# A change to a kernel

A Trainium2 kernel in Tile for eight cores. Each change is traced through the code before it is run; then its result is given, and at the end why.

## The inputs

From the reference program:

~~~python
D_MODEL = 1024
BATCH = 1
SEQ = 512
DEPTH = 1
CHUNK = 64
Q_BLOCK = 128
EPS = 1e-6
MLA_HEADS = 8
MLA_NOPE = 64
MLA_ROPE = 32
MLA_V = 64
MLA_Q_RANK = 384
MLA_KV_RANK = 256
ROPE_BASE = 10000.0
MLA_WIDTH = MLA_HEADS * MLA_V
DSA_HEADS = 8
DSA_HEAD_DIM = 64
DSA_WIDTH = DSA_HEADS * DSA_HEAD_DIM
IDX_HEADS = 8
IDX_DIM = 32
TOPK_MAX = 256
REL_BUCKETS = 32
REL_MAX_DIST = 128
IN_SPLITS = (MLA_Q_RANK, MLA_KV_RANK, MLA_ROPE, MLA_WIDTH,
             DSA_WIDTH, DSA_WIDTH, DSA_WIDTH, DSA_WIDTH,
             IDX_HEADS * IDX_DIM, IDX_DIM, IDX_HEADS,
             D_MODEL, D_MODEL)
IN_TOTAL = sum(IN_SPLITS)
kernel_name = 'hybrid_mla_dsa_gated_parallel'
_drawn_inputs = setup_float32
def setup_float32(seed: int = 0) -> dict:
    key = jax.random.key(0)
    ks = jax.random.split(key, 13)
    def dense(k, shape):
        return jax.random.normal(k, shape, jnp.float32) * shape[-2] ** -0.5
    def gain(k, shape):
        return 1.0 + 0.05 * jax.random.normal(k, shape, jnp.float32)
    return {
        'x': jax.random.normal(ks[0], (BATCH, SEQ, D_MODEL), jnp.float32),
        'norm_g': gain(ks[1], (DEPTH, D_MODEL)),
        'w_in': dense(ks[2], (DEPTH, D_MODEL, IN_TOTAL)),
        'g_q_lat': gain(ks[3], (DEPTH, MLA_Q_RANK)),
        'w_uq': dense(ks[4], (DEPTH, MLA_Q_RANK, MLA_HEADS * (MLA_NOPE + MLA_ROPE))),
        'g_kv_lat': gain(ks[5], (DEPTH, MLA_KV_RANK)),
        'w_ukv': dense(ks[6], (DEPTH, MLA_KV_RANK, MLA_HEADS * (MLA_NOPE + MLA_V))),
        'w_o_a': dense(ks[7], (DEPTH, MLA_WIDTH, D_MODEL)),
        'w_o_b': dense(ks[8], (DEPTH, DSA_WIDTH, D_MODEL)),
        'w_out': dense(ks[9], (DEPTH, D_MODEL, D_MODEL)),
        'rel_bias': 0.5 * jax.random.normal(ks[10], (REL_BUCKETS, DSA_HEADS), jnp.float32),
        'final_g': gain(ks[11], (D_MODEL,)),
    }
def setup_float32(seed=0):
    import zlib
    import numpy as np
    out = dict(_drawn_inputs(seed))
    spreads = {}
    factors = {'norm_g': 4.559, 'g_q_lat': 8.0, 'g_kv_lat': 8.0, 'rel_bias': 3.131}
    for name, (base, spread) in spreads.items():
        noise = np.random.default_rng([zlib.crc32(name.encode()), seed]).standard_normal(out[name].shape)
        drawn = base * np.exp(spread * noise) if base else spread * noise
        out[name] = __import__('jax').numpy.asarray(drawn.astype(out[name].dtype))
    for name, factor in factors.items():
        out[name] = (out[name] * factor).astype(out[name].dtype)
    return out
def setup_inputs():
    return {k: jnp.asarray(v).astype(jnp.bfloat16) for k, v in setup_float32(0).items()}
~~~

## The kernel

This version passes the check below. Parts that the changes do not touch are left out, as marked.

~~~python
import numpy as np
from concourse import mybir
import concourse.bass as bass
from concourse.libnrt import PhysicalAddress, get_dma_mask_from_physical, logical_to_physical_core_id
FP = mybir.dt.float32
BF = mybir.dt.bfloat16
FH = mybir.dt.float16
ALU = mybir.AluOpType
ACT = mybir.ActivationFunctionType
AX = mybir.AxisListType
GROUPS = [list(range(8))]
NEG = -1e30
def input_shard_spec():
    c8 = ("core_a", "core_b", "hbm")
    return {"x": (None, c8, None), "w_uq": (None, None, c8), "w_ukv": (None, None, c8)}
def _buckets(rel):
    n = np.abs(rel)
    nf = np.maximum(n, 1).astype(np.float32)
    large = 8 + (np.log(nf / np.float32(8)) / np.float32(np.log(128 / 8)) * 8).astype(np.int32)
    large = np.minimum(large, 15)
    return (rel > 0).astype(np.int32) * 16 + np.where(n < 8, n, large)
def _tables():
# ... lines 23 to 39 left out
    adm = np.zeros((8, 512), np.float32)
    for r in range(8):
        adm[r] = np.where(key < 64 * (r + 1), -key * 1e-35, NEG).reshape(256, 2).T.reshape(-1)
# ... lines 43 to 46 left out
    kr = np.concatenate([cs, cs, -sn, sn], 1)
# ... lines 48 to 53 left out
def kernel(tc, ins, outs):
    nc = tc.nc
    T = _tables()
    D = {k: nc.inline_tensor(v, name="tab_" + k) for k, v in T.items()}
    x, w, out = ins["x"][0], ins["w_in"][0], outs[0][0]
    from contextlib import ExitStack
    E = mybir.EngineType
    with ExitStack() as es:
# ... lines 62 to 64 left out
        dr = es.enter_context(tc.tile_pool(name="dr", bufs=1, space=bass.MemoryType.DRAM))
        def psum(shape, dt=FP, name="bank", tag="bank"):
            return pp.tile(shape, dt, name=name, tag=tag)
        def st(shape, dt=BF, name=None):
            return sb.tile(shape, dt, name=name)
        def mm(out_, lhsT, rhs, start=True, stop=True, **kw):
            nc.tensor.matmul(out_, lhsT=lhsT, rhs=rhs, start=start, stop=stop, **kw)
        def after(dma, what):
            tc.add_manual_dep(dma.ins, what.ins.name, mybir.DependencyInfo(mybir.DependencyClass.Sync, mybir.DependencyReason.DATA), reason="load order")
        def gather(dst, src, pat, kind, stream, behind=None):
            with tc.collective(replica_groups=GROUPS, shared_outs=[dst], sems=1, stream=stream) as cc:
                (recv,) = cc.sems
                inc = cc.remote_dma_broadcast_einops(dst, src, remote_sem=recv, **{kind: pat})
                trigger = cc.last_trigger
                if behind is not None:
                    after(trigger, behind)
                cc.wait_inc(recv, inc, acquire=[dst])
        xo = st([64, 1024], name="xo")
        cst = st([128, 832], name="cst")
        G = st([8, 128], name="G")
# ... lines 85 to 88 left out
        wl = st([128, 8, 672], name="wl")
        adm = st([128, 256], FP, name="adm")
        oneh = st([32, 1024], name="oneh")
        rb = st([32, 8], name="rb")
# ... lines 93 to 95 left out
        wg = st([128, 8, 256], name="wg")
        kr = st([64, 64], FP, name="kr")
        qr = st([128, 512], FH, name="qr")
        woa = st([128, 4, 1024], name="woa")
        wob = st([128, 4, 1024], name="wob")
        wo = st([128, 8, 1024], name="wo")
        fg = st([128, 512], name="fg")
        wr = w.rearrange("(k p) c -> p k c", p=128)
        nc.sync.dma_start(out=xo[:], in_=x[:, :])
        nc.scalar.dma_start(out=G[:], in_=ins["norm_g"][0].rearrange("(k p) -> k p", p=128))
        nc.sync.dma_start(out=cst[:, 0:192], in_=D["consts"][:, 0:192])
        nc.sync.dma_start(out=wi[:, 0:4, :], in_=wr[:, 0:4, 3232:3528])
        nc.sync.dma_start(out=wi[:, 4:8, :], in_=wr[:, 4:8, 3232:3528])
        nc.scalar.dma_start(out=idf[:], in_=D["fc"][0:64, 0:64])
        for c in range(0, 6, 2):
            nc.sync.dma_start(out=wl[:, c:c + 2, :], in_=wr[:, c:c + 2, 0:672])
        pid = nc.partition_id()
        for hf in range(2):
            nc.sync.dma_start(
                out=adm[hf * 64:hf * 64 + 64, :],
                in_=D["adm"][bass.ds(pid, 1), hf * 256:hf * 256 + 256].to_broadcast([64, 256]))
        nc.sync.dma_start(out=kr[:], in_=D["kr"][bass.ds(pid * 64, 64), :])
        nc.sync.dma_start(out=wl[:, 6:8, :], in_=wr[:, 6:8, 0:672])
        IDN = cst[:, 0:128]
        I2 = cst[:, 128:192]
        ANT = cst[:, 192:320]
        SEL = [cst[:, 320:448], cst[:, 448:576]]
        DM = cst[:, 576:704]
# ... lines 124 to 128 left out
        for j in range(2):
            nc.vector.memset(fin[j][:], 0.0)
        lm = st([128, 6, 64], FH, name="lm")
        nc.gpsimd.memset(lm[:, 5, :], 0.0)
        M = st([128, 136], FP, name="M")
        nc.gpsimd.memset(M[:, 7:8], 3e38)
        qz = st([128, 2, 8, 64], name="qz")
        nc.gpsimd.memset(qz[:], 0.0)
        def warm(n, tag="bank"):
            p = psum([128, 512], tag=tag)
            for i in range(n):
                mm(p[:], wm[:, 0:128], wm[:], i == 0, i == n - 1)
        def rsqrt(out_, ss, name):
            e = st(list(ss.shape), FP, name=name + "_e")
            nc.gpsimd.tensor_scalar(out=e[:], in0=ss, scalar1=1e-6, scalar2=None, op0=ALU.add)
            nc.gpsimd.tensor_tensor(out=out_, in0=e[:], in1=mh[0:ss.shape[0], :].to_broadcast(list(ss.shape)), op=ALU.pow)
        junk = st([128, 1024], name="junk")
        ss = st([64, 1], FP, name="ss")
        rs = st([64, 1], FP, name="rs")
        warm(6)
        px = psum([128, 8, 64], BF, tag="S")
        for k in range(8):
            nc.tensor.transpose(px[:, k, :], xo[:, k * 128:k * 128 + 128], IDN[0:64, 0:64])
# ... lines 152 to 156 left out
        HL = st([128, 8, 128], name="HL")
# ... lines 158 to 184 left out
        la = st([64, 640], FP, name="la")
        krl = st([64, 32], FP, name="krl")
        krs = st([64, 32], FP, name="krs")
        L0 = psum([128, 384])
        L1 = psum([128, 288])
        def latent(ks):
            for k in ks:
                mm(L1[:], HL[:, k, :], wl[:, k, 384:672], k == 0, k == 7)
                mm(L0[:], HL[:, k, :], wl[:, k, 0:384], k == 0, k == 7)
# ... lines 194 to 207 left out
        for hh in range(2):
            mm(pq[:, hh, :], qs[:, 4 * hh:4 * hh + 4, :].rearrange("p a b -> p (a b)"), idf[:])
        hm = st([128, 8, 64], name="hm")
        nc.vector.tensor_tensor(out=hm[:], in0=ph[:], in1=gl[:, 0:8].unsqueeze(2).to_broadcast([128, 8, 64]), op=ALU.mult)
        hT = st([128, 8, 8, 64], name="hT")
        gather(hT[:], hm[:], "R p k f -> S p R k f", "repeat", "h")
        qi = st([128, 2, 64], FP, name="qi")
        nc.scalar.activation(qi[:], pq[:], ACT.Copy)
        sg = st([128, 4], FP, name="sg")
        for hh in range(2):
            nc.vector.tensor_scalar(out=sg[hh * 64:hh * 64 + 64, :], in0=fk[:, 32 + 4 * hh:36 + 4 * hh], scalar1=0.0, scalar2=0.5, op0=ALU.is_ge, op1=ALU.subtract)
        Dw = st([128, 4, 64], FP, name="Dw")
        nc.vector.tensor_tensor(out=Dw[:], in0=I2.unsqueeze(1).to_broadcast([128, 4, 64]), in1=sg[:].unsqueeze(2).to_broadcast([128, 4, 64]), op=ALU.mult)
        d_ = nc.sync.dma_start(out=rb[:], in_=ins["rel_bias"][:, :])
        after(d_, km_copy)
        nc.sync.dma_start(out=oneh[:], in_=D["onehot"][:, :])
        nc.sync.dma_start(out=G2[0:3, :], in_=ins["g_q_lat"][0].rearrange("(k p) -> k p", p=128))
        nc.sync.dma_start(out=G2[3:5, :], in_=ins["g_kv_lat"][0].rearrange("(k p) -> k p", p=128))
        nc.sync.dma_start(out=wuq[:], in_=ins["w_uq"][0].rearrange("(b p) c -> p b c", p=128))
        nc.sync.dma_start(out=wukv[:], in_=ins["w_ukv"][0].rearrange("(b p) c -> p b c", p=128))
        for k in range(0, 8):
            nc.sync.dma_start(out=w5[:, k, :, :], in_=wr[:, k, bass.ds(pid * 64 + 672, 2112)].rearrange("p (a b) -> p a b", b=64)[:, 0:33:8, :])
        nc.sync.dma_start(out=cst[:, 192:832], in_=D["consts"][:, 192:832])
        nc.sync.dma_start(out=qr[:], in_=D["qr"][:, :])
        latent(range(4, 8))
        nc.scalar.activation(la[:, 384:640], L1[64:128, 0:256], ACT.Copy)
        nc.scalar.activation(la[:, 0:384], L0[64:128, :], ACT.Copy)
        nc.scalar.activation(krl[:], L1[64:128, 256:288], ACT.Copy)
        nc.vector.tensor_tensor(out=la[:, 384:640], in0=la[:, 384:640], in1=L1[0:64, 0:256], op=ALU.add)
        nc.vector.tensor_tensor(out=la[:, 0:384], in0=la[:, 0:384], in1=L0[0:64, :], op=ALU.add)
        junk2 = st([64, 256], FP, name="junk2")
        s2 = st([64, 2], FP, name="s2")
        rs2 = st([64, 1], FP, name="rs2")
        nc.gpsimd.tensor_tensor(out=rs2[:], in0=rs[:], in1=rs[:], op=ALU.mult)
        rl = st([128, 4, 512], FP, name="rl")
        for t in range(4):
            p = psum([128, 512], tag="S")
            for hh in range(2):
                nc.tensor.matmul(p[hh * 64:hh * 64 + 64, :], lhsT=qi[32 * t:32 * t + 32, hh, :], rhs=ki[32 * t:32 * t + 32, :, :], start=True, stop=True, tile_position=(32 * t, 64 * hh))
            if t % 2 == 0:
                nc.scalar.activation(rl[:, t, :], p[:], ACT.Relu)
            else:
                nc.vector.tensor_scalar(out=rl[:, t, :], in0=p[:], scalar1=0.0, scalar2=None, op0=ALU.max)
        nc.vector.tensor_tensor(out=krs[:], in0=krl[:], in1=L1[0:64, 256:288], op=ALU.add)
        nc.scalar.activation(junk[0:64, 0:384], la[:, 0:384], ACT.Square, scale=384 ** -0.5, accum_out=s2[:, 0:1])
        nc.vector.tensor_tensor_reduce(out=junk2[:], in0=la[:, 384:640], in1=la[:, 384:640], scale=1.0 / 256, scalar=0.0, op0=ALU.mult, op1=ALU.add, accum_out=s2[:, 1:2])
        k1 = st([64, 32], FP, name="k1")
        k2 = st([64, 32], FP, name="k2")
        kp = st([64, 32], FH, name="kp")
        nc.vector.scalar_tensor_tensor(out=k1[:], in0=krs[:], scalar=rs[:], in1=kr[:, 0:32], op0=ALU.mult, op1=ALU.mult)
        nc.vector.scalar_tensor_tensor(out=k2[:, 0:16], in0=krs[:, 16:32], scalar=rs[:], in1=kr[:, 32:48], op0=ALU.mult, op1=ALU.mult)
        nc.vector.scalar_tensor_tensor(out=k2[:, 16:32], in0=krs[:, 0:16], scalar=rs[:], in1=kr[:, 48:64], op0=ALU.mult, op1=ALU.mult)
        nc.vector.tensor_tensor(out=kp[:], in0=k1[:], in1=k2[:], op=ALU.add)
        warm(1)
        p = psum([128, 256])
        for t in (0, 2, 1, 3):
            for hf in range(2):
                mm(p[hf * 64:hf * 64 + 64, :], Dw[:, t, :], rl[:, t, hf::2], t == 0, t == 3)
        s0 = st([128, 256], FP, name="s0")
        nc.vector.tensor_tensor(out=s0[:], in0=p[:], in1=adm[:], op=ALU.add)
        sw = st([128, 256], FP, name="sw")
        rounds = iter(range(16))
        def topk(n, between=()):
            between = list(between)
            for _ in range(n):
                i = next(rounds)
                src = s0 if i == 0 else sw
                if i == 11:
                    nc.vector.match_replace(out=sw[:], in_to_replace=M[:, 88:96], in_values=sw[:], imm_value=-3e38)
                m8 = M[:, 8 + 8 * i:16 + 8 * i]
                nc.vector.max(out=m8, in_=src[:])
                if between:
                    between.pop(0)()
                if i != 10 and i < 15:
                    nc.vector.match_replace(out=sw[:], in_to_replace=m8, in_values=src[:], imm_value=-3e38)
                if between:
                    between.pop(0)()
            for b in between:
                b()
        idh = st([128, 128], FH, name="idh")
        nc.gpsimd.tensor_copy(idh[:], IDN)
        id2 = st([128, 64], FH, name="id2")
        nc.gpsimd.tensor_copy(id2[64:96, :].rearrange("p (a b) -> p a b", a=2), IDN[64:96, 64:96].unsqueeze(1).to_broadcast([32, 2, 32]))
        d2 = st([64, 2, 64], FP, name="d2")
        e2 = st([64, 2], FP, name="e2")
        r2 = st([64, 2], FP, name="r2")
        nc.gpsimd.tensor_scalar(out=e2[:], in0=s2[:], scalar1=rs2[:], scalar2=1e-6, op0=ALU.mult, op1=ALU.add)
        nc.gpsimd.tensor_tensor(out=r2[:], in0=e2[:], in1=mh[0:64, :].to_broadcast([64, 2]), op=ALU.pow)
        nc.gpsimd.tensor_tensor(out=r2[:], in0=r2[:], in1=rs[:].to_broadcast([64, 2]), op=ALU.mult)
        mk_d2 = lambda: nc.vector.tensor_tensor(out=d2[:], in0=IDN[0:64, 0:64].unsqueeze(1).to_broadcast([64, 2, 64]), in1=r2[:].unsqueeze(2).to_broadcast([64, 2, 64]), op=ALU.mult)
        topk(1, [mk_d2])
        pg2 = psum([128, 5], BF)
        nc.tensor.transpose(pg2[:], G2[:], IDN[0:5, 0:5])
        gl2 = st([128, 5], FP, name="gl2")
        nc.scalar.activation(gl2[:], pg2[:], ACT.Copy)
        rv = st([8, 1024], name="rv")
        for j in range(2):
            p = psum([8, 512])
            mm(p[:], rb[:], oneh[:, j * 512:j * 512 + 512])
            nc.scalar.activation(rv[:, j * 512:j * 512 + 512], p[:], ACT.Copy)
        rd = dr.tile([8, 1024], BF, name="rd")
        nc.sync.dma_start(out=rd[:], in_=rv[:])
        kvm = st([128, 512], name="kvm")
        qm = st([128, 8, 64], name="qm")
        pqk = psum([128, 512], name="pqk")
        def qk(ks):
            for k in ks:
                mm(pqk[:], w5[:, k, 1:3, :].rearrange("p a b -> p (a b)"), hT[:, :, k, :], k == 0, k == 7)
        qk(range(2))
        p = psum([128, 6, 64], FP)
        for b in range(5):
            mm(p[:, b, :], la[:, b * 128:b * 128 + 128], d2[:, b // 3, :])
        mm(p[64:96, 5, :], kp[:], idh[0:64, 0:64])
        nc.scalar.activation(lm[:, 0:5, :], p[:, 0:5, :], ACT.Copy)
        lm_copy = nc.scalar.activation(lm[64:96, 5, :], p[64:96, 5, :], ACT.Copy)
        for k in range(0, 8, 4):
            d_ = nc.sync.dma_start(out=wg[:, k:k + 4, :], in_=wr[:, k:k + 4, bass.ds(pid * 256 + 3528, 256)])
            if k == 0:
                after(d_, lm_copy)
        lt = st([128, 8, 6, 64], FH, name="lt")
        gather(lt[:], lm[:], "R p b f -> S p R b f", "repeat", "lat")
        qk(range(2, 8))
        for hf in range(2):
            r = slice(hf * 64, hf * 64 + 64)
            nc.scalar.activation(kvm[r, 0:256], pqk[64:128, hf * 256:hf * 256 + 256], ACT.Copy)
        p = psum([128, 4, 64])
        for r in range(8):
            o = (r % 2) * 64
            for k in range(8):
                mm(p[o:o + 64, r // 2, :], hT[:, r, k, :], w5[:, k, 3, :], k == 0, k == 7)
        kv_copy = nc.scalar.activation(kvm[:, 256:512], p[:].rearrange("p a b -> p (a b)"), ACT.Copy)
        kva = st([128, 8, 512], name="kva")
        gather(kva[:], kvm[:], "R p f -> S p R f", "repeat", "kv")
        for hf in range(2):
            r = slice(hf * 64, hf * 64 + 64)
            nc.scalar.activation(qm[r, :, :].rearrange("p a b -> p (a b)"), pqk[0:64, :], ACT.Copy, scale=0.125)
        qa = st([128, 8, 64], name="qa")
        gather(qa[:], qm[:], "R p S f -> S p R f", "rearrange", "q")
        for hf in range(2):
            r = slice(hf * 64, hf * 64 + 64)
            nc.gpsimd.tensor_copy(qz[r, hf, :, :], qa[r, :, :])
        B = st([128, 4, 512], name="B")
        for hh in range(2):
            v = rd[hh:hh + 1, bass.ds(449 - 64 * pid, 575)]
            src = bass.AP(tensor=v.tensor, offset=v.offset, ap=[[1, 64], [2048, 4], [1, 512]])
            d_ = nc.sync.dma_start(out=B[hh * 64:hh * 64 + 64, :, :], in_=src)
            if hh == 0:
                after(d_, kv_copy)
        woar = ins["w_o_a"][0].rearrange("(t p) c -> p t c", p=128)
        wobr = ins["w_o_b"][0].rearrange("(t p) c -> p t c", p=128)
        wor = ins["w_out"][0].rearrange("(k p) c -> p k c", p=128)
        nc.sync.dma_start(out=woa[:, 0:2, :], in_=woar[:, 0:2, :])
        nc.sync.dma_start(out=woa[:, 2:4, :], in_=woar[:, 2:4, :])
        nc.sync.dma_start(out=wob[:, 0:2, :], in_=wobr[:, 0:2, :])
        uq = st([128, 3, 128], FH, name="uq")
        ukv = st([128, 2, 128], FH, name="ukv")
        for b in range(2):
            nc.gpsimd.tensor_scalar(out=ukv[:, b, :], in0=wukv[:, b, :], scalar1=gl2[:, 3 + b:4 + b], scalar2=None, op0=ALU.mult)
        for b in range(3):
            nc.gpsimd.tensor_scalar(out=uq[:, b, 0:96], in0=wuq[:, b, :], scalar1=gl2[:, b:1 + b], scalar2=None, op0=ALU.mult)
        nc.gpsimd.tensor_copy(uq[:, :, 96:112], uq[:, :, 80:96])
        nc.gpsimd.tensor_copy(uq[:, :, 112:128], uq[:, :, 64:80])
        th = st([128, 512], FP, name="th")
        zc = st([128, 512], FP, name="zc")
        zap = st([64, 512], FP, name="zap")
        zb = st([64, 8, 64], name="zb")
        zg = st([128, 8, 2, 64], name="zg")
        v3 = lambda a: a.rearrange("p (r f) -> p r f", f=64)
        pz = psum([128, 512], name="pz")
        def zmm(ks):
            for k in ks:
                for o in range(2):
                    mm(pz[o * 64:o * 64 + 64, :], w5[:, k, 4 * o, :], hT[:, :, k, :], k == 0, k == 7)
        zmm(range(4))
        qT = st([128, 512], FH, name="qT")
        kT = st([128, 512], FH, name="kT")
        pk_ = psum([128, 512])
        mm(pk_[64:128, :], id2[64:96, :], lt[64:96, :, 5, :], True, True, tile_position=(64, 64))
        for b in range(2):
            mm(pk_[0:64, :], ukv[:, b, 0:64], lt[:, :, 3 + b, :], b == 0, b == 1)
        pq_ = psum([128, 512])
        for b in range(3):
            mm(pq_[:], uq[:, b, :], lt[:, :, b, :], b == 0, b == 2)
        nc.scalar.activation(kT[:], pk_[:], ACT.Copy)
        topk(8)
        nc.vector.tensor_tensor(out=qT[:], in0=pq_[:], in1=qr[:], op=ALU.mult)
        zmm(range(4, 8))
        va = st([128, 4, 64], name="va")
        pva = psum([128, 4, 64], name="pva")
        for kb in range(4):
            for i in range(2):
                for b in range(2):
                    mm(pva[i * 64:i * 64 + 64, kb, :], lt[:, 2 * kb + i, 3 + b, :], ukv[:, b, 64:128], b == 0, b == 1)
        def gate_mm(i):
            p = psum([128, 8, 64])
            for k in range(8):
                mm(p[:].rearrange("p a b -> p (a b)"), wg[:, k, i * 128:i * 128 + 128], hT[:, :, k, :], k == 0, k == 7)
            return p
        def gate_act(i, p):
            return nc.scalar.activation(zg[:, :, i, :], p[:], ACT.Tanh, scale=0.5)
        nm = st([128, 4], FP, name="nm")
        sm = st([128, 4], FP, name="sm")
# ... lines 410 to 414 left out
        for qb in range(4):
            n = 128 * (qb + 1)
            p = psum([128, 512], tag="S")
            sp.append(p)
            mm(p[:, 0:n], qT[:, qb * 128:qb * 128 + 128], kT[:, 0:n], True, False)
            mm(p[:, qb * 128:n], IDN, DM, False, True)
        pg0 = gate_mm(0)
        def mla_max(qb):
            n = 128 * (qb + 1)
            nc.vector.tensor_reduce(out=nm[:, qb:qb + 1], in_=sp[qb][:, 0:n], axis=AX.X, op=ALU.max, negate=True)
            nc.scalar.activation(Pm[qb][:, 0:n], sp[qb][:, 0:n], ACT.Exp, bias=nm[:, qb:qb + 1], accum_out=sm[:, qb:qb + 1])
        def mla_rec(qb):
            nc.vector.reciprocal(ri[:, qb:qb + 1], sm[:, qb:qb + 1])
        def mla_dg(qb):
            nc.vector.tensor_scalar(out=dgm[:, qb, :], in0=IDN, scalar1=ri[:, qb:qb + 1], scalar2=None, op0=ALU.mult)
        pT = [None] * 4
        def mla_T(qb):
            pT[qb] = psum([128, 4, 128], name=f"pT{qb}")
            for kb in range(qb + 1):
                mm(pT[qb][:, kb, :], Pm[qb][:, kb * 128:kb * 128 + 128], dgm[:, qb, :])
        def mla_TC(qb):
            return nc.scalar.activation(PTm[qb][:, 0:qb + 1, :], pT[qb][:, 0:qb + 1, :], ACT.Copy)
        def mla_pv(qb):
            for kb in range(qb + 1):
                mm(py[0:64, qb * 128:qb * 128 + 128], va[:, kb, :], PTm[qb][:, kb, :], kb == 0, kb == qb)
        pS = [None] * 4
        def dsa_logits(t):
            pS[t] = psum([128, 512], name=f"pS{t}", tag="S")
            mm(pS[t][:], ANT, B[:, t, :], True, False)
            for kh in range(2):
                for hh in range(2):
                    mm(pS[t][hh * 64:hh * 64 + 64, kh * 256:kh * 256 + 256], qz[:, kh, 2 * t + hh, :], kva[:, 2 * t + hh, 0:256], False, False)
        topk(1, [lambda: mla_max(0), lambda: mla_max(1)])
        nc.scalar.activation(va[:], pva[:], ACT.Copy)
        nc.scalar.activation(th[:], pz[:], ACT.Tanh, scale=0.5)
        nc.scalar.activation(zc[:], pz[:], ACT.Copy, scale=0.25)
        topk(1, [lambda: (mla_rec(0), mla_max(2)), lambda: mla_dg(0)])
        mla_T(0)
        mla_TC(0)
        dsa_logits(0)
        mla_rec(1)
        mla_max(3)
        mla_dg(1)
        mla_T(1)
        gate_act(0, pg0)
        mla_TC(1)
        dsa_logits(1)
        nc.scalar.activation(th[:], th[:], ACT.Copy, bias=1.0)
        nc.gpsimd.tensor_tensor(out=zap[:], in0=th[0:64, :], in1=zc[0:64, :], op=ALU.mult)
        nc.gpsimd.tensor_tensor(out=zb[:], in0=v3(th[64:128, :]), in1=v3(zc[64:128, :]), op=ALU.mult)
        mla_rec(2)
        mla_dg(2)
        mla_T(2)
        mla_TC(2)
        py = psum([128, 512], name="py")
        mla_pv(0)
        mla_pv(1)
        dsa_logits(2)
        mla_rec(3)
        mla_dg(3)
        mla_T(3)
        mla_TC(3)
        mla_pv(2)
        dsa_logits(3)
        mla_pv(3)
        zbr = st([64, 8, 64], name="zbr")
        gather(zbr[:], zb[:], "R p S f -> S p R f", "rearrange", "zb")
        zz = st([128, 4, 64], FP, name="zz")
        zv = zbr[:].rearrange("p (t h) f -> p t h f", h=2)
        for h in range(2):
            nc.gpsimd.tensor_copy(zz[h * 64:h * 64 + 64, :, :], zv[:, :, h, :])
        d_ = nc.sync.dma_start(out=wob[:, 2:4, :], in_=wobr[:, 2:4, :])
        C = st([128, 129], FP, name="C")
        mn = st([128, 129], FP, name="mn")
        thr = st([128, 1], FP, name="thr")
# ... lines 490 to 492 left out
        def threshold(a, b):
            for hf in range(2):
                nc.vector.tensor_scalar(out=C[hf * 64:hf * 64 + 64, a:b], in0=M[64 - hf * 64:128 - hf * 64, 7 + a:7 + b], scalar1=-5e29, scalar2=None, op0=ALU.max)
            lo_, hi_ = 128 - (b - 1), 128 - a
            nc.vector.scalar_tensor_tensor(out=mn[:, a:b], in0=M[:, 7 + lo_:8 + hi_], scalar=-5e29, in1=C[:, a:b][:, ::-1], op0=ALU.max, op1=ALU.min)
            nc.vector.tensor_reduce(out=thr[:], in_=mn[:, a:b], axis=AX.X, op=ALU.max)
        threshold(40, 89)
        nc.vector.tensor_tensor(out=bad[:], in0=M[:, 95:96], in1=thr[:], op=ALU.is_gt)
        pbad = psum([1, 1])
        mm(pbad[:], bad[:], cst[:, 704:705])
        nc.vector.tensor_copy(nbad[:], pbad[:])
        more = nc.values_load(nbad[:], engines=[E.DVE], min_val=0, max_val=128)
        with tc.If(more > 0):
            topk(5)
            threshold(0, 129)
        nc.vector.tensor_scalar(out=ma[:], in0=s0[:], scalar1=thr[:], scalar2=NEG, op0=ALU.is_lt, op1=ALU.mult)
        ya = st([64, 8, 64], name="ya")
        ya_op = nc.vector.tensor_tensor(out=ya[:].rearrange("p a b -> p (a b)"), in0=py[0:64, :], in1=zap[:], op=ALU.mult)
        yr = st([64, 8, 64], name="yr")
        gather(yr[:], ya[:], "R p S f -> S p R f", "rearrange", "ya")
        y2 = st([128, 4, 64], name="y2")
        yrv = yr[:].rearrange("p (t h) f -> p t h f", h=2)
        for h in range(2):
            y2_op = nc.gpsimd.tensor_copy(y2[h * 64:h * 64 + 64, :, :], yrv[:, :, h, :])
        for t in range(4):
            for hf in range(2):
                mm(pS[t][:, hf::2], SEL[hf], ma[:], False, hf == 1)
        pg1 = gate_mm(1)
        TA = st([128, 4, 2, 64], name="TA")
        def a_half(pA, j):
            for cb in range(4 * j, 4 * j + 4):
                for t in range(4):
                    mm(pA[:, cb, :], woa[:, t, cb * 128:cb * 128 + 128], y2[:, t, :], t == 0, t == 3)
        def a_gate(pA):
            nc.vector.scalar_tensor_tensor(out=TA[:], in0=zr[:, 0:4, :, :], scalar=1.0, in1=pA[:].rearrange("p (a b) f -> p a b f", b=2), op0=ALU.add, op1=ALU.mult)
        def a_out(po, cbs):
            for cb in cbs:
                for hf in range(2):
                    mm(po[hf * 64:hf * 64 + 64, :], TA[:, cb // 2, cb % 2, :], wo[:, cb, hf * 512:hf * 512 + 512], False, False)
        nb = st([128, 4], FP, name="nb")
        sb_ = st([128, 4], FP, name="sb_")
# ... lines 534 to 538 left out
        pv = psum([128, 4, 64], name="pv")
        def smax(t):
            nc.vector.tensor_reduce(out=nb[:, t:t + 1], in_=pS[t][:], axis=AX.X, op=ALU.max, negate=True)
            nc.scalar.activation(Pb[t][:], pS[t][:], ACT.Exp, bias=nb[:, t:t + 1], accum_out=sb_[:, t:t + 1])
        def norm(t):
            p = psum([128, 4, 128])
            for kb in range(4):
                mm(p[:, kb, :], Pb[t][:, kb * 128:kb * 128 + 128], dgb[:, t, :])
            return p
        def pvs(t, p):
            if t == 0:
                nc.vector.tensor_copy(PTb[t][:], p[:])
            else:
                nc.scalar.activation(PTb[t][:], p[:], ACT.Copy)
            for kb in range(4):
                for hh in range(2):
                    r = slice(hh * 64, hh * 64 + 64)
                    mm(pv[r, t, :], kva[:, 2 * t + hh, 256 + kb * 64:320 + kb * 64], PTb[t][:, kb, hh * 64:hh * 64 + 64], kb == 0, kb == 3)
        def gated(t):
            nc.vector.tensor_tensor(out=y3[:, t, :], in0=pv[:, t, :], in1=zz[:, t, :], op=ALU.mult)
        def b_side(t):
            for cb in range(8):
                mm(pB[:, cb, :], wob[:, t, cb * 128:cb * 128 + 128], y3[:, t, :], t == 0 and cb == 0, t == 3 and cb == 7)
        pA = psum([128, 8, 64], name="pA")
        def dg(t):
            nc.vector.reciprocal(rb_[:, t:t + 1], sb_[:, t:t + 1])
            nc.vector.tensor_scalar(out=dgb[:, t, :], in0=IDN, scalar1=rb_[:, t:t + 1], scalar2=None, op0=ALU.mult)
        pA = psum([128, 8, 64], name="pA")
        for t in range(4):
            smax(t)
        last_g = gate_act(1, pg1)
        zr = st([128, 8, 2, 64], name="zr")
        gather(zr[:], zg[:], "R p S a f -> S p R a f", "rearrange", "zg", y2_op)
        for c in range(0, 8, 2):
            d_ = nc.sync.dma_start(out=wo[:, c:c + 2, :], in_=wor[:, c:c + 2, :])
            if c == 0:
                after(d_, ya_op)
            if c == 4:
                after(d_, last_g)
        for hf in range(2):
            nc.sync.dma_start(out=fg[hf * 64:hf * 64 + 64, :], in_=ins["final_g"][hf * 512:hf * 512 + 512].unsqueeze(0).to_broadcast([64, 512]))
        nc.sync.dma_start(out=psm[:], in_=D["fc"][:, 128:256])
        dg(0)
        n0 = norm(0)
# ... lines 583 to 596 left out
        for hf in range(2):
# ... lines 598 to 610 left out
        def merge(j):
            c = slice(4 * j, 4 * j + 4)
            nc.vector.scalar_tensor_tensor(out=mg[:, c, :].rearrange("p (a b) f -> p a b f", b=2), in0=zr[:, 4 + 2 * j:6 + 2 * j, :, :], scalar=1.0, in1=pB[:, c, :].rearrange("p (a b) f -> p a b f", b=2), op0=ALU.add, op1=ALU.mult)
            c = slice(2 if j == 0 else 4, 4 * j + 4)
            nc.vector.tensor_tensor(out=mg[:, c, :], in0=mg[:, c, :], in1=tav[:, c, :], op=ALU.add)
# ... lines 616 to 628 left out
        of = [st([128, 256], name=f"of{j}") for j in range(2)]
# ... lines 630 to 654 left out
~~~

## The check

Each version is built for the chip and then run in the instruction-level simulator with its race detector on. The run must end, and the outputs must be finite and agree with the reference within bounds. A version can fail by a data race, a semaphore race, a deadlock, NaN or inf, wrong values, a read of memory that it has not written, or a refusal by the build. The simulator fills memory that was never written with NaN and refuses most reads of bytes that still belong to an earlier tile. Tile gives a tile its slot at its first write; tiles of one tag take their slots in the order in which the code first writes them, while other ready work may be reordered; a deadlock over slots is found when the kernel is built. The race detector takes semaphore waits and drains, with what follows from them, as order. Queue order serves between TensorE's matmuls and transposes, except in the row-tile case below; on another engine it does not order a compute instruction's write after an earlier compute instruction's read, whatever the distance. It also counts as data races, when nothing orders them, two engines on one PSUM bank and 32-partition quadrant, reads included; two matmuls from different row tiles of one tiling mode into one bank and quadrant; and two Pool instructions in which different Q7 cores both read or both write the same 16 partitions, the cores being counted from each operand's start partition. A wait on an engine's compute instruction covers its earlier compute instructions. Most reads of SBUF or PSUM bytes last written under another tensor's name are refused, padding included.

## Change 1, to the kernel above

~~~diff
--- before.py
+++ after.py
@@ -109,13 +109,8 @@
         nc.scalar.dma_start(out=idf[:], in_=D["fc"][0:64, 0:64])
         for c in range(0, 6, 2):
             nc.sync.dma_start(out=wl[:, c:c + 2, :], in_=wr[:, c:c + 2, 0:672])
+        nc.sync.dma_start(out=wl[:, 6:8, :], in_=wr[:, 6:8, 0:672])
         pid = nc.partition_id()
-        for hf in range(2):
-            nc.sync.dma_start(
-                out=adm[hf * 64:hf * 64 + 64, :],
-                in_=D["adm"][bass.ds(pid, 1), hf * 256:hf * 256 + 256].to_broadcast([64, 256]))
-        nc.sync.dma_start(out=kr[:], in_=D["kr"][bass.ds(pid * 64, 64), :])
-        nc.sync.dma_start(out=wl[:, 6:8, :], in_=wr[:, 6:8, 0:672])
         IDN = cst[:, 0:128]
         I2 = cst[:, 128:192]
         ANT = cst[:, 192:320]
@@ -132,8 +127,6 @@
         nc.gpsimd.memset(lm[:, 5, :], 0.0)
         M = st([128, 136], FP, name="M")
         nc.gpsimd.memset(M[:, 7:8], 3e38)
-        qz = st([128, 2, 8, 64], name="qz")
-        nc.gpsimd.memset(qz[:], 0.0)
         def warm(n, tag="bank"):
             p = psum([128, 512], tag=tag)
             for i in range(n):
@@ -221,6 +214,11 @@
         d_ = nc.sync.dma_start(out=rb[:], in_=ins["rel_bias"][:, :])
         after(d_, km_copy)
         nc.sync.dma_start(out=oneh[:], in_=D["onehot"][:, :])
+        for hf in range(2):
+            nc.sync.dma_start(
+                out=adm[hf * 64:hf * 64 + 64, :],
+                in_=D["adm"][bass.ds(pid, 1), hf * 256:hf * 256 + 256].to_broadcast([64, 256]))
+        nc.sync.dma_start(out=kr[:], in_=D["kr"][bass.ds(pid * 64, 64), :])
         nc.sync.dma_start(out=G2[0:3, :], in_=ins["g_q_lat"][0].rearrange("(k p) -> k p", p=128))
         nc.sync.dma_start(out=G2[3:5, :], in_=ins["g_kv_lat"][0].rearrange("(k p) -> k p", p=128))
         nc.sync.dma_start(out=wuq[:], in_=ins["w_uq"][0].rearrange("(b p) c -> p b c", p=128))
@@ -229,18 +227,15 @@
             nc.sync.dma_start(out=w5[:, k, :, :], in_=wr[:, k, bass.ds(pid * 64 + 672, 2112)].rearrange("p (a b) -> p a b", b=64)[:, 0:33:8, :])
         nc.sync.dma_start(out=cst[:, 192:832], in_=D["consts"][:, 192:832])
         nc.sync.dma_start(out=qr[:], in_=D["qr"][:, :])
-        latent(range(4, 8))
-        nc.scalar.activation(la[:, 384:640], L1[64:128, 0:256], ACT.Copy)
-        nc.scalar.activation(la[:, 0:384], L0[64:128, :], ACT.Copy)
-        nc.scalar.activation(krl[:], L1[64:128, 256:288], ACT.Copy)
-        nc.vector.tensor_tensor(out=la[:, 384:640], in0=la[:, 384:640], in1=L1[0:64, 0:256], op=ALU.add)
-        nc.vector.tensor_tensor(out=la[:, 0:384], in0=la[:, 0:384], in1=L0[0:64, :], op=ALU.add)
         junk2 = st([64, 256], FP, name="junk2")
         s2 = st([64, 2], FP, name="s2")
         rs2 = st([64, 1], FP, name="rs2")
-        nc.gpsimd.tensor_tensor(out=rs2[:], in0=rs[:], in1=rs[:], op=ALU.mult)
+        nc.gpsimd.tensor_scalar(out=rs2[:], in0=ss[:], scalar1=1e-6, scalar2=1e-6, op0=ALU.add, op1=ALU.mult)
+        latent(range(4, 7))
         rl = st([128, 4, 512], FP, name="rl")
         for t in range(4):
+            if t == 3:
+                latent(range(7, 8))
             p = psum([128, 512], tag="S")
             for hh in range(2):
                 nc.tensor.matmul(p[hh * 64:hh * 64 + 64, :], lhsT=qi[32 * t:32 * t + 32, hh, :], rhs=ki[32 * t:32 * t + 32, :, :], start=True, stop=True, tile_position=(32 * t, 64 * hh))
@@ -248,6 +243,11 @@
                 nc.scalar.activation(rl[:, t, :], p[:], ACT.Relu)
             else:
                 nc.vector.tensor_scalar(out=rl[:, t, :], in0=p[:], scalar1=0.0, scalar2=None, op0=ALU.max)
+        nc.scalar.activation(la[:, 384:640], L1[64:128, 0:256], ACT.Copy)
+        nc.scalar.activation(la[:, 0:384], L0[64:128, :], ACT.Copy)
+        nc.scalar.activation(krl[:], L1[64:128, 256:288], ACT.Copy)
+        nc.vector.tensor_tensor(out=la[:, 384:640], in0=la[:, 384:640], in1=L1[0:64, 0:256], op=ALU.add)
+        nc.vector.tensor_tensor(out=la[:, 0:384], in0=la[:, 0:384], in1=L0[0:64, :], op=ALU.add)
         nc.vector.tensor_tensor(out=krs[:], in0=krl[:], in1=L1[0:64, 256:288], op=ALU.add)
         nc.scalar.activation(junk[0:64, 0:384], la[:, 0:384], ACT.Square, scale=384 ** -0.5, accum_out=s2[:, 0:1])
         nc.vector.tensor_tensor_reduce(out=junk2[:], in0=la[:, 384:640], in1=la[:, 384:640], scale=1.0 / 256, scalar=0.0, op0=ALU.mult, op1=ALU.add, accum_out=s2[:, 1:2])
@@ -258,7 +258,6 @@
         nc.vector.scalar_tensor_tensor(out=k2[:, 0:16], in0=krs[:, 16:32], scalar=rs[:], in1=kr[:, 32:48], op0=ALU.mult, op1=ALU.mult)
         nc.vector.scalar_tensor_tensor(out=k2[:, 16:32], in0=krs[:, 0:16], scalar=rs[:], in1=kr[:, 48:64], op0=ALU.mult, op1=ALU.mult)
         nc.vector.tensor_tensor(out=kp[:], in0=k1[:], in1=k2[:], op=ALU.add)
-        warm(1)
         p = psum([128, 256])
         for t in (0, 2, 1, 3):
             for hf in range(2):
@@ -288,45 +287,50 @@
         nc.gpsimd.tensor_copy(idh[:], IDN)
         id2 = st([128, 64], FH, name="id2")
         nc.gpsimd.tensor_copy(id2[64:96, :].rearrange("p (a b) -> p a b", a=2), IDN[64:96, 64:96].unsqueeze(1).to_broadcast([32, 2, 32]))
-        d2 = st([64, 2, 64], FP, name="d2")
+        ln = st([64, 640], FH, name="ln")
         e2 = st([64, 2], FP, name="e2")
         r2 = st([64, 2], FP, name="r2")
-        nc.gpsimd.tensor_scalar(out=e2[:], in0=s2[:], scalar1=rs2[:], scalar2=1e-6, op0=ALU.mult, op1=ALU.add)
+        nc.gpsimd.tensor_scalar(out=e2[:], in0=s2[:], scalar1=rs2[:], scalar2=None, op0=ALU.add)
         nc.gpsimd.tensor_tensor(out=r2[:], in0=e2[:], in1=mh[0:64, :].to_broadcast([64, 2]), op=ALU.pow)
-        nc.gpsimd.tensor_tensor(out=r2[:], in0=r2[:], in1=rs[:].to_broadcast([64, 2]), op=ALU.mult)
-        mk_d2 = lambda: nc.vector.tensor_tensor(out=d2[:], in0=IDN[0:64, 0:64].unsqueeze(1).to_broadcast([64, 2, 64]), in1=r2[:].unsqueeze(2).to_broadcast([64, 2, 64]), op=ALU.mult)
-        topk(1, [mk_d2])
         pg2 = psum([128, 5], BF)
         nc.tensor.transpose(pg2[:], G2[:], IDN[0:5, 0:5])
         gl2 = st([128, 5], FP, name="gl2")
         nc.scalar.activation(gl2[:], pg2[:], ACT.Copy)
         rv = st([8, 1024], name="rv")
+        prv = [psum([8, 512], name=f"prv{j}", tag="S") for j in range(2)]
         for j in range(2):
-            p = psum([8, 512])
-            mm(p[:], rb[:], oneh[:, j * 512:j * 512 + 512])
-            nc.scalar.activation(rv[:, j * 512:j * 512 + 512], p[:], ACT.Copy)
-        rd = dr.tile([8, 1024], BF, name="rd")
-        nc.sync.dma_start(out=rd[:], in_=rv[:])
+            mm(prv[j][:], rb[:], oneh[:, j * 512:j * 512 + 512])
+        nc.scalar.activation(rv[:, 0:512], prv[0][:], ACT.Copy)
+        nc.scalar.activation(ln[:, 0:384], la[:, 0:384], ACT.Copy, scale=r2[:, 0:1])
+        nc.scalar.activation(ln[:, 384:640], la[:, 384:640], ACT.Copy, scale=r2[:, 1:2])
         kvm = st([128, 512], name="kvm")
         qm = st([128, 8, 64], name="qm")
         pqk = psum([128, 512], name="pqk")
         def qk(ks):
             for k in ks:
                 mm(pqk[:], w5[:, k, 1:3, :].rearrange("p a b -> p (a b)"), hT[:, :, k, :], k == 0, k == 7)
-        qk(range(2))
+        qk(range(1))
+        warm(1)
+        qk(range(1, 3))
         p = psum([128, 6, 64], FP)
         for b in range(5):
-            mm(p[:, b, :], la[:, b * 128:b * 128 + 128], d2[:, b // 3, :])
+            mm(p[:, b, :], ln[:, b * 128:b * 128 + 128], idh[0:64, 0:64])
         mm(p[64:96, 5, :], kp[:], idh[0:64, 0:64])
         nc.scalar.activation(lm[:, 0:5, :], p[:, 0:5, :], ACT.Copy)
         lm_copy = nc.scalar.activation(lm[64:96, 5, :], p[64:96, 5, :], ACT.Copy)
-        for k in range(0, 8, 4):
-            d_ = nc.sync.dma_start(out=wg[:, k:k + 4, :], in_=wr[:, k:k + 4, bass.ds(pid * 256 + 3528, 256)])
-            if k == 0:
-                after(d_, lm_copy)
         lt = st([128, 8, 6, 64], FH, name="lt")
         gather(lt[:], lm[:], "R p b f -> S p R b f", "repeat", "lat")
-        qk(range(2, 8))
+        nc.scalar.activation(rv[:, 512:1024], prv[1][:], ACT.Copy)
+        rd = dr.tile([8, 1024], BF, name="rd")
+        nc.sync.dma_start(out=rd[:], in_=rv[:])
+        B = st([128, 4, 512], name="B")
+        for hh in range(2):
+            v = rd[hh:hh + 1, bass.ds(449 - 64 * pid, 575)]
+            src = bass.AP(tensor=v.tensor, offset=v.offset, ap=[[1, 64], [2048, 4], [1, 512]])
+            d_ = nc.sync.dma_start(out=B[hh * 64:hh * 64 + 64, :, :], in_=src)
+            if hh == 0:
+                after(d_, lm_copy)
+        qk(range(3, 8))
         for hf in range(2):
             r = slice(hf * 64, hf * 64 + 64)
             nc.scalar.activation(kvm[r, 0:256], pqk[64:128, hf * 256:hf * 256 + 256], ACT.Copy)
@@ -343,15 +347,9 @@
             nc.scalar.activation(qm[r, :, :].rearrange("p a b -> p (a b)"), pqk[0:64, :], ACT.Copy, scale=0.125)
         qa = st([128, 8, 64], name="qa")
         gather(qa[:], qm[:], "R p S f -> S p R f", "rearrange", "q")
-        for hf in range(2):
-            r = slice(hf * 64, hf * 64 + 64)
-            nc.gpsimd.tensor_copy(qz[r, hf, :, :], qa[r, :, :])
-        B = st([128, 4, 512], name="B")
-        for hh in range(2):
-            v = rd[hh:hh + 1, bass.ds(449 - 64 * pid, 575)]
-            src = bass.AP(tensor=v.tensor, offset=v.offset, ap=[[1, 64], [2048, 4], [1, 512]])
-            d_ = nc.sync.dma_start(out=B[hh * 64:hh * 64 + 64, :, :], in_=src)
-            if hh == 0:
+        for k in range(0, 8, 4):
+            d_ = nc.sync.dma_start(out=wg[:, k:k + 4, :], in_=wr[:, k:k + 4, bass.ds(pid * 256 + 3528, 256)])
+            if k == 0:
                 after(d_, kv_copy)
         woar = ins["w_o_a"][0].rearrange("(t p) c -> p t c", p=128)
         wobr = ins["w_o_b"][0].rearrange("(t p) c -> p t c", p=128)
@@ -389,7 +387,7 @@
         for b in range(3):
             mm(pq_[:], uq[:, b, :], lt[:, :, b, :], b == 0, b == 2)
         nc.scalar.activation(kT[:], pk_[:], ACT.Copy)
-        topk(8)
+        topk(9)
         nc.vector.tensor_tensor(out=qT[:], in0=pq_[:], in1=qr[:], op=ALU.mult)
         zmm(range(4, 8))
         va = st([128, 4, 64], name="va")
@@ -398,9 +396,9 @@
             for i in range(2):
                 for b in range(2):
                     mm(pva[i * 64:i * 64 + 64, kb, :], lt[:, 2 * kb + i, 3 + b, :], ukv[:, b, 64:128], b == 0, b == 1)
-        def gate_mm(i):
-            p = psum([128, 8, 64])
-            for k in range(8):
+        def gate_mm(i, ks=range(8), p=None):
+            p = p or psum([128, 8, 64])
+            for k in ks:
                 mm(p[:].rearrange("p a b -> p (a b)"), wg[:, k, i * 128:i * 128 + 128], hT[:, :, k, :], k == 0, k == 7)
             return p
         def gate_act(i, p):
@@ -418,7 +416,6 @@
             sp.append(p)
             mm(p[:, 0:n], qT[:, qb * 128:qb * 128 + 128], kT[:, 0:n], True, False)
             mm(p[:, qb * 128:n], IDN, DM, False, True)
-        pg0 = gate_mm(0)
         def mla_max(qb):
             n = 128 * (qb + 1)
             nc.vector.tensor_reduce(out=nm[:, qb:qb + 1], in_=sp[qb][:, 0:n], axis=AX.X, op=ALU.max, negate=True)
@@ -443,47 +440,7 @@
             mm(pS[t][:], ANT, B[:, t, :], True, False)
             for kh in range(2):
                 for hh in range(2):
-                    mm(pS[t][hh * 64:hh * 64 + 64, kh * 256:kh * 256 + 256], qz[:, kh, 2 * t + hh, :], kva[:, 2 * t + hh, 0:256], False, False)
-        topk(1, [lambda: mla_max(0), lambda: mla_max(1)])
-        nc.scalar.activation(va[:], pva[:], ACT.Copy)
-        nc.scalar.activation(th[:], pz[:], ACT.Tanh, scale=0.5)
-        nc.scalar.activation(zc[:], pz[:], ACT.Copy, scale=0.25)
-        topk(1, [lambda: (mla_rec(0), mla_max(2)), lambda: mla_dg(0)])
-        mla_T(0)
-        mla_TC(0)
-        dsa_logits(0)
-        mla_rec(1)
-        mla_max(3)
-        mla_dg(1)
-        mla_T(1)
-        gate_act(0, pg0)
-        mla_TC(1)
-        dsa_logits(1)
-        nc.scalar.activation(th[:], th[:], ACT.Copy, bias=1.0)
-        nc.gpsimd.tensor_tensor(out=zap[:], in0=th[0:64, :], in1=zc[0:64, :], op=ALU.mult)
-        nc.gpsimd.tensor_tensor(out=zb[:], in0=v3(th[64:128, :]), in1=v3(zc[64:128, :]), op=ALU.mult)
-        mla_rec(2)
-        mla_dg(2)
-        mla_T(2)
-        mla_TC(2)
-        py = psum([128, 512], name="py")
-        mla_pv(0)
-        mla_pv(1)
-        dsa_logits(2)
-        mla_rec(3)
-        mla_dg(3)
-        mla_T(3)
-        mla_TC(3)
-        mla_pv(2)
-        dsa_logits(3)
-        mla_pv(3)
-        zbr = st([64, 8, 64], name="zbr")
-        gather(zbr[:], zb[:], "R p S f -> S p R f", "rearrange", "zb")
-        zz = st([128, 4, 64], FP, name="zz")
-        zv = zbr[:].rearrange("p (t h) f -> p t h f", h=2)
-        for h in range(2):
-            nc.gpsimd.tensor_copy(zz[h * 64:h * 64 + 64, :, :], zv[:, :, h, :])
-        d_ = nc.sync.dma_start(out=wob[:, 2:4, :], in_=wobr[:, 2:4, :])
+                    mm(pS[t][hh * 64:hh * 64 + 64, kh * 256:kh * 256 + 256], qa[kh * 64:kh * 64 + 64, 2 * t + hh, :], kva[kh * 64:kh * 64 + 64, 2 * t + hh, 0:256], False, False, tile_position=(kh * 64, hh * 64))
         C = st([128, 129], FP, name="C")
         mn = st([128, 129], FP, name="mn")
         thr = st([128, 1], FP, name="thr")
@@ -496,27 +453,65 @@
             lo_, hi_ = 128 - (b - 1), 128 - a
             nc.vector.scalar_tensor_tensor(out=mn[:, a:b], in0=M[:, 7 + lo_:8 + hi_], scalar=-5e29, in1=C[:, a:b][:, ::-1], op0=ALU.max, op1=ALU.min)
             nc.vector.tensor_reduce(out=thr[:], in_=mn[:, a:b], axis=AX.X, op=ALU.max)
+        topk(1)
+        topk(1)
+        mla_max(0)
+        nc.scalar.activation(va[:], pva[:], ACT.Copy)
         threshold(40, 89)
         nc.vector.tensor_tensor(out=bad[:], in0=M[:, 95:96], in1=thr[:], op=ALU.is_gt)
+        mla_max(1)
+        mla_max(2)
+        dsa_logits(0)
+        dsa_logits(1)
         pbad = psum([1, 1])
         mm(pbad[:], bad[:], cst[:, 704:705])
         nc.vector.tensor_copy(nbad[:], pbad[:])
+        mla_rec(0)
+        mla_dg(0)
+        mla_max(3)
+        mla_rec(1)
+        mla_dg(1)
+        nc.scalar.activation(th[:], pz[:], ACT.Tanh, scale=0.5)
+        nc.scalar.activation(zc[:], pz[:], ACT.Copy, scale=0.25)
+        mla_T(0)
+        mla_TC(0)
+        mla_T(1)
+        mla_TC(1)
+        dsa_logits(2)
+        nc.scalar.activation(th[:], th[:], ACT.Copy, bias=1.0)
+        nc.gpsimd.tensor_tensor(out=zap[:], in0=th[0:64, :], in1=zc[0:64, :], op=ALU.mult)
+        nc.gpsimd.tensor_tensor(out=zb[:], in0=v3(th[64:128, :]), in1=v3(zc[64:128, :]), op=ALU.mult)
+        dsa_logits(3)
+        py = psum([128, 512], name="py")
+        mla_pv(0)
+        mla_pv(1)
+        pg0 = gate_mm(0, range(4))
         more = nc.values_load(nbad[:], engines=[E.DVE], min_val=0, max_val=128)
         with tc.If(more > 0):
             topk(5)
             threshold(0, 129)
         nc.vector.tensor_scalar(out=ma[:], in0=s0[:], scalar1=thr[:], scalar2=NEG, op0=ALU.is_lt, op1=ALU.mult)
-        ya = st([64, 8, 64], name="ya")
-        ya_op = nc.vector.tensor_tensor(out=ya[:].rearrange("p a b -> p (a b)"), in0=py[0:64, :], in1=zap[:], op=ALU.mult)
-        yr = st([64, 8, 64], name="yr")
-        gather(yr[:], ya[:], "R p S f -> S p R f", "rearrange", "ya")
-        y2 = st([128, 4, 64], name="y2")
-        yrv = yr[:].rearrange("p (t h) f -> p t h f", h=2)
-        for h in range(2):
-            y2_op = nc.gpsimd.tensor_copy(y2[h * 64:h * 64 + 64, :, :], yrv[:, :, h, :])
         for t in range(4):
             for hf in range(2):
                 mm(pS[t][:, hf::2], SEL[hf], ma[:], False, hf == 1)
+        for q in (2, 3):
+            mla_rec(q)
+            mla_dg(q)
+        mla_T(2)
+        mla_TC(2)
+        mla_T(3)
+        mla_TC(3)
+        mla_pv(2)
+        mla_pv(3)
+        gate_mm(0, range(4, 8), pg0)
+        gate_act(0, pg0)
+        zbr = st([64, 8, 64], name="zbr")
+        gather(zbr[:], zb[:], "R p S f -> S p R f", "rearrange", "zb")
+        zz = st([128, 4, 64], FP, name="zz")
+        zv = zbr[:].rearrange("p (t h) f -> p t h f", h=2)
+        for h in range(2):
+            nc.gpsimd.tensor_copy(zz[h * 64:h * 64 + 64, :, :], zv[:, :, h, :])
+        d_ = nc.sync.dma_start(out=wob[:, 2:4, :], in_=wobr[:, 2:4, :])
         pg1 = gate_mm(1)
         TA = st([128, 4, 2, 64], name="TA")
         def a_half(pA, j):
@@ -564,8 +559,18 @@
             nc.vector.reciprocal(rb_[:, t:t + 1], sb_[:, t:t + 1])
             nc.vector.tensor_scalar(out=dgb[:, t, :], in0=IDN, scalar1=rb_[:, t:t + 1], scalar2=None, op0=ALU.mult)
         pA = psum([128, 8, 64], name="pA")
-        for t in range(4):
-            smax(t)
+        smax(0)
+        smax(1)
+        ya = st([64, 8, 64], name="ya")
+        ya_op = nc.vector.tensor_tensor(out=ya[:].rearrange("p a b -> p (a b)"), in0=py[0:64, :], in1=zap[:], op=ALU.mult)
+        yr = st([64, 8, 64], name="yr")
+        gather(yr[:], ya[:], "R p S f -> S p R f", "rearrange", "ya")
+        y2 = st([128, 4, 64], name="y2")
+        yrv = yr[:].rearrange("p (t h) f -> p t h f", h=2)
+        for h in range(2):
+            y2_op = nc.gpsimd.tensor_copy(y2[h * 64:h * 64 + 64, :, :], yrv[:, :, h, :])
+        smax(2)
+        smax(3)
         last_g = gate_act(1, pg1)
         zr = st([128, 8, 2, 64], name="zr")
         gather(zr[:], zg[:], "R p S a f -> S p R a f", "rearrange", "zg", y2_op)
~~~

### Trace

1. The diff in order.
 - `wl[:, 6:8]` load moves ahead of `pid`; the `adm` and `kr` loads move to after `oneh`.
 - `qz` and its memset go.
 - `rs2` becomes `(ss + 1e-6) * 1e-6`; `latent` is split into `range(4, 7)` and `range(7, 8)` inside the `rl` loop (banks L0, L1, tag `S`).
 - The `la`/`krl` evacuation moves after the `rl` loop; `warm(1)` moves.
 - `d2` becomes `ln` [64, 640] fp16; `e2` and `r2` are simplified; `topk(1, [mk_d2])` goes.
 - `prv` are two tag-`S` tiles; the `B` loads come earlier; `rd` and the `wg` loads come later.
 - `topk(9)` replaces `topk(8)`; `gate_mm` takes `ks` and `p`.
 - `dsa_logits` reads `qa` and `kva` in 64-partition halves with `tile_position=(kh * 64, hh * 64)`.
 - The MLA and DSA phases, threshold, mask, `zb` and `ya` gathers, and `smax` are reordered.

2. Moved loads. `adm` is first read by `s0`, `kr` by `k1`, both written after the new positions. `wl[:, 6:8]` is written before `latent(range(4, 7))` reads k = 6. Each read still follows its DMA in the code, so the tile dependency places the wait.

3. Is the `rs2` algebra the same? Old: r2 = (s2·rs² + 1e-6)^-0.5 · rs. With rs² = 1/(ss + 1e-6), as `rsqrt` computes, that equals (s2 + 1e-6·(ss + 1e-6))^-0.5. New: `rs2` = (ss + 1e-6)·1e-6, `e2` = s2 + rs2, `r2` = e2 raised to `mh`. They agree, provided the hidden lines fill `rs` by `rsqrt` from `ss`; the producer of `ss` is left out. All operands are SBUF, legal for Pool.

4. `latent` split. k runs 4, 5, 6, then 7 at t = 3, with stop at k = 7. L0 and L1 keep their two banks; the `rl` products go to tag `S`, a separate pool tag, so their starts clear no bits of L0 or L1. The evacuation is written after k = 7. In the `rl` loop each t is a new tile, so row tiles 0, 32, 64, 96 do not share a live bank.

5. `ln`. ScalarE writes columns 0:384 with `scale=r2[:, 0:1]` and 384:640 with `r2[:, 1:2]`, both [64, 1] SBUF pointers. The five products read `ln` blocks of 128 with `idh[0:64, 0:64]`, both fp16: block b covers columns 128b to 128b + 127, so 5 × 128 = 640, all written. The old `d2` carried r2 on its diagonal; the scale now rides in `ln`. Values are normalised, within fp16 range.

6. `prv`, `rd`, `B`. `rv` is written in two halves, 0:512 then 512:1024, before `rd` is stored. `B` reads `rd` after that DMA in code order. `wg` is loaded after `kv_copy` is named; `gate_mm` reads it later. No unwritten byte appears.

7. Round count. Old: 1 + 8 + 1 + 1 = 11, then 5 in the `If`. New: 9 + 1 + 1 = 11, then 5. Round 10 writes `M[:, 88:96]`; `threshold(40, 89)` follows, and then `bad` reads column 95. Inside the `If`, round 11 performs the deferred replace. Counts match.

8. Slots. The buffer counts are left out. For tag `S`, `pS[0]` and `pS[1]` come after `mla_max(0..2)`, and `pS[2]`, `pS[3]` after `mla_max(3)`; each can take a bank freed by a finished Exp. For tag `bank`, `py` and `pg0` stay open while `pT2` and `pT3` are used. `pbad`, `pT0` and `pT1` are read by instructions that do not need later tiles. `py` is held until `ya`, which needs only `mla_pv(3)`, `zap` and earlier VectorE work. No cycle shows in the printed lines.

9. `gate_mm(0, range(4))` starts at k = 0, and the second call with `pg0` continues at k = 4 to 7 with stop at 7. It is one bank and one group with nothing else starting in it, so the partial sum survives the `If`.

10. `dsa_logits(t)`. Values first: `qz` held the query half for `kh` in partitions 64·kh to 64·kh + 63 and zeros elsewhere. The new operands take exactly those 64 rows of `qa` and `kva`, so the sum is the same, and `qa` and `kva` are filled by their gathers.

11. Is the order of the four small matmuls enough? For t = 0, after the full-array ANT product with start, the sequence is:
 - kh 0, hh 0: position (0, 0), `pS[0][0:64, 0:256]`;
 - kh 0, hh 1: position (0, 64), `pS[0][64:128, 0:256]`;
 - kh 1, hh 0: position (64, 0), `pS[0][0:64, 256:512]`;
 - kh 1, hh 1: position (64, 64), `pS[0][64:128, 256:512]`.
 The tile is 512 fp32 = 2048 bytes, one bank. The first and third write quadrants 0 and 1 of that bank from row tiles 0 and 64 in one 64×64 mode; the second and fourth do the same in quadrants 2 and 3. Disjoint columns do not help: the Trainium skill's PSUM page says different row tiles may not access one bank at the same time, and that two such writes into one bank and quadrant raise the collision error.

12. Does anything order the pair? All four are TensorE instructions. Tile gives such a pair queue order only, and queue order does not serve across row tiles of one tiling mode that write one bank and quadrant. Between the first and the third stands only the kh 0, hh 1 matmul, with no semaphore wait or drain. The TensorE page also describes matmuls in distinct row groups as running concurrently, starting about 4 ns apart. The operands `qa` and `kva` were waited for by the earlier matmuls or come from the same gathers, so no wait on another engine that has seen the first matmul finish falls between. The old zero-padded `qz` made K = 128, one row tile for all four. The suspicion stands, for t = 0 to 3.

13. Remaining places. The mask products `SEL[hf]` are K = 128 and read after `ma`; `smax` follows them. `ya` sits after `smax(1)` and before the `zr` gather that needs `y2_op`. `zz` and `wob` only move. Nothing there fails earlier.

14. Forecast: the row-tile collision in `dsa_logits` arises on every schedule, because the pair always sits on one queue with no wait between. No build refusal or slot deadlock is visible before it. The race detector should report a data race on the `pS` bank.

Verdict before the run: it fails with a data race (chance of passing: 4 in 100).

### Result

The version failed with a data race.

~~~text
concourse.bass_interp.WorkerRaceCondition: Worker process crashed during simulation: 2 (exit code 1), 4 (exit code 1), 6 (exit code 1), 7 (exit code 1)
Worker 2 raised bass_rust.PsumBankConflict: PSUM bank conflict (core 1): PE WRITE(pS0_610) and the earlier PE WRITE(pS0_610) both use PSUM bank 7, partitions 0-31, and nothing orders them: the earlier instruction is PE instruction #381 and engine PE is only synchronized with PE instructions through #365. PSUM collision: two Tensor Engine matmuls from different row tiles (stationary operands at SBUF partitions 0 and 64, tiling mode 64x64) write the same PSUM bank quadrant (partitions 0-63 and 0-63) without ordering. The PE array runs different row tiles of one tiling mode concurrently; on trn2  [cut]
Prior Instruction I-612 :  PE Matmult wait:S[DMAHOSTGEN0_88]>=64 out=[dt.float32@pS0_610_set:[[512, 64], [1, 256]]] in=[dt.bfloat16@kva_467_set:[[4096, 64], [1, 256]], dt.bfloat16@qa_475_set:[[512, 64], [1, 64]]] start_tensor_calc=False stop_tensor_calc=False tile_size=(64, 64) tile_position=(0, 0) ldweights=False  layer=timed_kernel
Current Instruction I-614 :  PE Matmult out=[dt.float32@pS0_610_set+256:[[512, 64], [1, 256]]] in=[dt.bfloat16@kva_467_set+262144:[[4096, 64], [1, 256]], dt.bfloat16@qa_475_set+32768:[[512, 64], [1, 64]]] start_tensor_calc=False stop_tensor_calc=False tile_size=(64, 64) tile_position=(64, 0) ldweights=False  layer=timed_kernel
Prior Instruction Traceback:
File "kernel.py", line 464, in kernel
dsa_logits(0)
File "kernel.py", line 443, in dsa_logits
mm(pS[t][hh * 64:hh * 64 + 64, kh * 256:kh * 256 + 256], qa[kh * 64:kh * 64 + 64, 2 * t + hh, :], kva[kh * 64:kh * 64 + 64, 2 * t + hh, 0:256], False, False, tile_position=(kh * 64, hh * 64))
File "kernel.py", line 71, in mm
nc.tensor.matmul(out_, lhsT=l
~~~

## Trying a fix

Steps 11 and 12 found this: I-612 at tile_position (0, 0) and I-614 at (64, 0) write pS0_610 in bank 7, with PE synchronized only through #365. Zero-padded qz must return, so that all four products contract over 128 partitions in one row tile.

~~~diff
--- before.py
+++ after.py
@@ -128,4 +128,6 @@
         M = st([128, 136], FP, name="M")
         nc.gpsimd.memset(M[:, 7:8], 3e38)
+        qz = st([128, 2, 8, 64], name="qz")
+        nc.gpsimd.memset(qz[:], 0.0)
         def warm(n, tag="bank"):
             p = psum([128, 512], tag=tag)
@@ -348,4 +350,7 @@
         qa = st([128, 8, 64], name="qa")
         gather(qa[:], qm[:], "R p S f -> S p R f", "rearrange", "q")
+        for hf in range(2):
+            r = slice(hf * 64, hf * 64 + 64)
+            nc.gpsimd.tensor_copy(qz[r, hf, :, :], qa[r, :, :])
         for k in range(0, 8, 4):
             d_ = nc.sync.dma_start(out=wg[:, k:k + 4, :], in_=wr[:, k:k + 4, bass.ds(pid * 256 + 3528, 256)])
@@ -441,5 +446,5 @@
             for kh in range(2):
                 for hh in range(2):
-                    mm(pS[t][hh * 64:hh * 64 + 64, kh * 256:kh * 256 + 256], qa[kh * 64:kh * 64 + 64, 2 * t + hh, :], kva[kh * 64:kh * 64 + 64, 2 * t + hh, 0:256], False, False, tile_position=(kh * 64, hh * 64))
+                    mm(pS[t][hh * 64:hh * 64 + 64, kh * 256:kh * 256 + 256], qz[:, kh, 2 * t + hh, :], kva[:, 2 * t + hh, 0:256], False, False)
         C = st([128, 129], FP, name="C")
         mn = st([128, 129], FP, name="mn")
~~~

With K = 128 no two products come from different row tiles, and the zeros leave the sums unchanged. The early memset precedes the Pool work behind r2, which ScalarE waits for on the way to qm, so the copies after the gather stay ordered. qz takes 2048 bytes per partition beside the new ln, a likely fit. The larger risk is a fault in the reordered tail that this stop hid. Chance of passing: 81 in 100.

The patched version passed the check.

The run passed, so with `qz` back no fault that the check reports remains; the patched version was not run on a chip. The patch cures the fault. It gives up the removal of `qz`: one memset and two Pool copies after the `qa` gather return. "Zero-padded qz must return" is too strong, since a semaphore wait between the `kh` 0 and the `kh` 1 products would also order the row tiles. Separate PSUM tiles for the two `kh` halves would not fit as the code stands: the four `pS` are open together and would take all eight banks, while `py` is open too. The pass bears out the guessed fit.

## Why change 1 failed

The rule that decides the case is that queue order does not serve between two TensorE matmuls from different row tiles of one tiling mode that write one PSUM bank and quadrant. It stands in the check and the message, and the Trainium skill's PSUM page leaves that ordering to software. Before the change, the zero rows of `qz` kept these matmuls at full height, where queue order sufficed.

The hazard is real on a chip: the PSUM page measured error 1004 for such pairs at 4 or more fp32 columns, and these have 256. This kernel on a chip: not run.

The trace in hindsight. The forecast was right. Steps 11 and 12 decided it, and they hold: the message names exactly the pair of the first and third matmuls for t = 0. Step 3 rested on the left-out producers of `ss` and `rs`, and step 8 on left-out buffer counts. The patched version passes with those lines and tag orders unchanged, which settles both doubts for the check.

To carry over. When a zero-padded K = 128 matmul is split into K = 64 halves by `tile_position`, check whether matmuls from different row tiles write one PSUM bank and quadrant with no wait between them; disjoint columns do not separate them.
